# A change to a kernel

A Trainium2 kernel in raw Bass for eight cores. Each change is traced through the code before it is run; then its result is given, and at the end why.

## The inputs

From the reference program:

~~~python
D_MODEL = 1024
BATCH = 32
SEQ = 2048
DEPTH = 1
N_HEADS = 16
N_KV_HEADS = 4
HEAD_DIM = 64
D_ATTN = N_HEADS * HEAD_DIM
D_KV = N_KV_HEADS * HEAD_DIM
WINDOW = 128
BLOCK = 128
KSPAN = BLOCK + 2 * WINDOW
NEG_INF = -1e30
D_CONV = D_MODEL
CONV_WIDTH = 3
N_EXPERTS = 16
CAPACITY_FACTOR = 2
D_FF_EXPERT = 2048
DEEPNORM_ALPHA = (2.0 * DEPTH) ** 0.25
DEEPNORM_BETA = (8.0 * DEPTH) ** -0.25
LN_EPS = 1e-5
IN_SPLITS = (D_ATTN, D_KV, D_KV, D_CONV, D_CONV, D_CONV, D_MODEL, D_MODEL)
D_IN = sum(IN_SPLITS)
SPLIT_IDX = [int(c) for c in np.cumsum(IN_SPLITS)[:-1]]
def setup_inputs(seed: int = 0) -> dict:
    key = jax.random.key(seed)
    ks = jax.random.split(key, 18)
    f32 = jnp.float32
    nrm = lambda k, s: jax.random.normal(k, s, f32)
    L = DEPTH
    col_scale = np.ones((D_IN,), np.float32)
    col_scale[D_ATTN + D_KV:D_ATTN + 2 * D_KV] = DEEPNORM_BETA
    w_in = nrm(ks[3], (L, D_MODEL, D_IN)) * (D_MODEL ** -0.5) * jnp.asarray(col_scale)
    return {
        "x": nrm(ks[0], (BATCH, SEQ, D_MODEL)),
        "ln0_g": 1.0 + 0.02 * nrm(ks[1], (D_MODEL,)),
        "ln0_b": 0.02 * nrm(ks[2], (D_MODEL,)),
        "w_in": w_in,
        "conv_w": nrm(ks[4], (L, CONV_WIDTH, D_CONV)) * (CONV_WIDTH ** -0.5),
        "attn_sink": 0.5 * nrm(ks[5], (L, N_HEADS)),
        "w_attn_o": nrm(ks[6], (L, D_ATTN, D_MODEL)) * (D_ATTN ** -0.5) * DEEPNORM_BETA,
        "w_conv_o": nrm(ks[7], (L, D_CONV, D_MODEL)) * (D_CONV ** -0.5) * DEEPNORM_BETA,
        "w_out": nrm(ks[8], (L, D_MODEL, D_MODEL)) * (D_MODEL ** -0.5) * DEEPNORM_BETA,
        "ln1_g": 1.0 + 0.02 * nrm(ks[9], (L, D_MODEL)),
        "ln1_b": 0.02 * nrm(ks[10], (L, D_MODEL)),
        "w_router": nrm(ks[11], (L, D_MODEL, N_EXPERTS)) * (D_MODEL ** -0.5),
        "w_gate": nrm(ks[12], (L, N_EXPERTS, D_MODEL, D_FF_EXPERT)) * (D_MODEL ** -0.5),
        "w_up": nrm(ks[13], (L, N_EXPERTS, D_MODEL, D_FF_EXPERT)) * (D_MODEL ** -0.5),
        "w_down": nrm(ks[14], (L, N_EXPERTS, D_FF_EXPERT, D_MODEL)) * (D_FF_EXPERT ** -0.5) * DEEPNORM_BETA,
        "ln2_g": 1.0 + 0.02 * nrm(ks[15], (L, D_MODEL)),
        "ln2_b": 0.02 * nrm(ks[16], (L, D_MODEL)),
    }
~~~

## The kernel

This version passes the check below. Parts that the changes do not touch are left out, as marked.

~~~python
import numpy as np
import concourse.bass as bass
import concourse.mybir as mybir
from contextlib import ExitStack
from concourse.bass_utils import run_bass_kernel_spmd
F32 = mybir.dt.float32
BF16 = mybir.dt.bfloat16
I32 = mybir.dt.int32
U32 = mybir.dt.uint32
AF = mybir.ActivationFunctionType
ALU = mybir.AluOpType
D = 1024
SEQ = 2048
NT16 = SEQ // 128
NEXP = 16
CAP = 256
DFF = 2048
ALPHA = 2.0 ** 0.25
EPS = 1e-5
NCORES = 8
WBIG_COLS = 9728
OQ, OKV, OCONV, OE1, OE2, OWO = 0, 1024, 1536, 4608, 6656, 8704
NFS = 7
PPS = 27
def key_blocks(n):
    return [kb for kb in (n - 1, n, n + 1) if 0 <= kb < NT16]
class Program:
    def __init__(self, nseq):
        self.nseq = nseq
        self.steps = []
        self.seen = {}
        self.ordinal = {}
        self.held = {}
        self.bank_of = {}
        self.former = {}
        self.turn = {}
    def take(self, use, bank):
        self.bank_of[use] = bank
        self.former[use] = self.held.get(bank)
        self.held[bank] = use
    def next_bank(self, ring):
        i = self.turn.get(ring, 0)
        self.turn[ring] = i + 1
        return ring[i % len(ring)]
    def put(self, *st):
        k = st[0]
        self.seen[k] = self.seen.get(k, 0) + 1
        self.ordinal[st] = self.seen[k]
        self.steps.append(st)
        if k in ("q", "k", "v"):
            self.take(st + (0,), self.next_bank((0, 1, 2, 3)))
        elif k == "cv":
            self.take(st + (0,), st[4] if st[4] < 2 else 2 + (st[2] * 4 + st[3]) % 2)
        elif k == "p3":
            self.take(st + (0,), st[5])
        elif k == "qk":
            for kbi in range(len(key_blocks(st[2]))):
                self.take(st + (kbi,), self.next_bank((4, 5, 6)))
        elif k in ("pv", "otr", "xtr", "rt"):
            self.take(st + (0,), 7)
        elif k == "wo":
            self.take(st + (0,), 4)
            self.take(st + (1,), 5)
        elif k == "x1t":
            self.take(st + (0,), 6)
    def at(self, *st):
        return self.ordinal[st]
def spread(P, main, side):
    done = 0
    for i, st in enumerate(main):
        P.put(*st)
        upto = (i + 1) * len(side) // len(main)
        while done < upto:
            for x in side[done]:
                P.put(*x)
            done += 1
def order_of_work(nseq):
    P = Program(nseq)
    NJ = 2 * nseq
    def norm_out(s, t0, n, turn=None):
        side = [[("zl", s, t0), ("zl", s, t0 + 1)]]
        if turn is not None:
            side.append([("xr", turn, t0)])
        for t in range(t0, t0 + n + 1):
            last = t == t0 + n
            side.append([] if last else [("wo", s, t)])
            side.append([] if t == t0 else [("rt", s, t - 1)])
            side.append([] if t == t0 else [("ex", s, t - 1)])
            side.append([] if t == t0 else [("sm", s, t - 1)])
            if not last:
                side.append([("ln1b", s, t)])
                side.append([("xtr", turn, t)] if turn is not None else [])
                side.append([("x1b", s, t), ("x1t", s, t, 0)])
                side.append([("x1t", s, t, 1)] + ([("zl", s, t + 2)] if t + 2 < t0 + n else []))
                if turn is not None:
                    side.append([("xev", turn, t)] + ([("xr", turn, t + 1)] if t + 1 < t0 + n else []))
        return side
    def norm_in(s, t0, n):
        side = []
        for t in range(t0, t0 + n + 1):
            side.append([("ln0", s, t)] if t < t0 + n else [])
            side.append([])
            if t > t0:
                side.append([("ln0b", s, t - 1), ("x16", s, t - 1)] + ([("xl", s, t + 2)] if t + 2 < NT16 else []))
        return side
    def both(*sides):
        keyed = [(a + (b - a) * (i + 0.5) / len(x), g) for x, a, b in sides for i, g in enumerate(x)]
        return [g for _, g in sorted(keyed, key=lambda p: p[0])]
    def first_rows(t0, n):
        side = []
        for t in range(t0, t0 + n + 2):
            side.append([("xev", 0, t - 2)] if t >= t0 + 2 else [])
            side.append([("ln0", 0, t)] if t < t0 + n else [])
            if t0 < t <= t0 + n:
                side.append([("ln0b", 0, t - 1), ("x16", 0, t - 1)] + ([("xl", 0, t + 2)] if t + 2 < NT16 else []))
                side.append([("xtr", 0, t - 1)])
        return side
    def heads(s, n0, n1):
        side = []
        b0, b1 = 4 * n0, 4 * n1
        for b in range(b0, b1 + 3):
            if b < b1:
                side.append([("qk", s, b // 4, b % 4)])
            if b - 2 >= b0 and (b - 2) % 4 == 3:
                side.append([("otr", s, (b - 2) // 4)])
                side.append([("oev", s, (b - 2) // 4)])
            if b0 <= b - 1 < b1:
                side.append([("pv", s, (b - 1) // 4, (b - 1) % 4)])
                side.append([("on", s, (b - 1) // 4, (b - 1) % 4)])
        return side
    def load(p):
        if p < nseq * PPS:
            P.put("wl", p)
    def project(s, h):
        m = []
        for c in range(8):
            m += [("q", s, c, tg) for tg in (2 * h, 2 * h + 1)]
            if h == 1 and c % 4 == 3:
                m.append(("wl", s * PPS + 3 + c // 4))
        for j in range(2):
            m += [("k", s, j, tg) for tg in (2 * h, 2 * h + 1)]
        m += [("v", s, t) for t in range(8 * h, 8 * h + 8)]
        if h == 1:
            m.append(("wl", s * PPS + 5))
        return m
# ... lines 146 to 159 left out
    def merge(s, h):
        m = []
        for c in range(8):
            for tg in (2 * h, 2 * h + 1):
                m += [("p3", s, h, c, tg, i) for i in range(4)]
            p = s * PPS + 14 + 8 * h + c
            if p < nseq * PPS:
                m.append(("wl", p))
        return m
# ... lines 169 to 173 left out
        for st in g:
# ... lines 175 to 190 left out
        for st in x:
            P.put(*st)
    state = {"issued": 0}
    def want(i):
        while state["issued"] < min(NEXP * 8 - 4, i + 3):
            P.put("ml", state["issued"])
            state["issued"] += 1
# ... lines 198 to 224 left out
    def one_fin():
        i = ready.pop(0)
        if i % NT16 == 0:
            for m in range(NFS - 3):
                P.put("fl", i + m)
        if i % NT16 + NFS - 3 < NT16:
            P.put("fl", i + NFS - 3)
        if i >= 2:
            P.put("fo", i - 2)
        P.put("fs", i)
        if i >= 1:
            P.put("fc", i - 1)
# ... lines 237 to 249 left out
    while ready:
        one_fin()
    P.put("fc", nseq * NT16 - 1)
    P.put("fo", nseq * NT16 - 2)
    P.put("fo", nseq * NT16 - 1)
    return P
def build(nseq):
    NT = nseq * SEQ
    NJ = 2 * nseq
    NR = nseq * 16
    NG = NT // 8 // 128
    SOS = list(range(0, 256 * nseq, 512))
    nc = bass.Bass("TRN2", target_bir_lowering=False)
    P = order_of_work(nseq)
    at = P.at
    def din(name, shape, dt=F32):
        return nc.dram_tensor(name, shape, dt, kind="ExternalInput").ap()
# ... lines 267 to 279 left out
    out_d = nc.dram_tensor("out", [NT, D], F32, kind="ExternalOutput").ap()
    xn_d = nc.dram_tensor("xn_s", [NT, D], F32, kind="Internal").ap()
    x16_d = nc.dram_tensor("x16_s", [NT, D], BF16, kind="Internal").ap()
    x1b_d = nc.dram_tensor("x1b_s", [NT, D], BF16, kind="Internal").ap()
    acc_d = nc.dram_tensor("acc_s", [NT, D], F32, kind="Internal").ap()
    aff_d = nc.dram_tensor("aff_s", [64, SEQ], F32, kind="Internal").ap()
    ctx = ExitStack()
    ctx = ExitStack()
    with ctx:
        def sb(name, shape, dt):
            return ctx.enter_context(nc.sbuf_tensor("s_" + name, shape, dt))
        def sem(name):
            return ctx.enter_context(nc.semaphore(name))
# ... lines 293 to 315 left out
        ps_t = ctx.enter_context(nc.psum_tensor("p_ps", [128, 8, 512], F32))
        xnT = xnT_t[:, :].rearrange("p (c t) -> p c t", c=8)
        qv = bufQ_t[:, :].rearrange("p (n c t) -> p n c t", n=16, c=8)
        cvT = bufY_t[:, :].rearrange("p (h c t) -> p h c t", h=2, c=8)
        kT = kv_t[:, 0:4096].rearrange("p (c t) -> p c t", c=2)
# ... lines 321 to 335 left out
        turn_v = W_t[:, 5120:5376]
        turn_i = W_t[:, 5376:5632]
        both_v = W_t[:, 5632:5888].rearrange("p (a c) -> p a c", a=2)
        both_i = W_t[:, 5888:6144].rearrange("p (a c) -> p a c", a=2)
        pick = W_t[:, 2048:2176].rearrange("p (a c) -> p a c", a=2)
        best = W_t[:, 2176:2304].rearrange("p (a c) -> p a c", a=2)
        def Wf(off, n):
            return W_t[:, off:off + n]
        def Wb(off, n):
            return W_t[:, off:off + n].bitcast(BF16)
        def psb(b):
            return ps_t[:, b, :]
        def ps8b(b):
            return ps_t[:, b, :].bitcast(BF16).rearrange("p (c t) -> p c t", c=8)
        def xin(i):
            return Wf((i % 3) * 1024, 1024)
        def xn16(i):
            return Wb(3072 if i % 2 == 0 or i >= 16 else 5632, 512)
        def rows16(i):
            if i < 16:
                return xn16(i)
            return Wb(5632 if i % 16 < 8 else 3584 + (i % 2) * 512, 512)
        def out_area(i, off, n):
            t = bufQ_t if i % 16 < 8 else bufY_t
            o = (0 if i % 16 < 8 else 8192) + off
            return t[:, o:o + n]
        def zb(i):
            return out_area(i, (i % 2) * 2048, 2048).bitcast(F32)
        def x1T(i):
            return out_area(i, 4096, 2048).bitcast(F32).rearrange("p (c t) -> p c t", c=8)
        def x1b(i):
            return out_area(i, 6144 + (i % 2) * 1024, 1024)
        def merged(h):
            return (kv_t if h == 0 else bufY_t)[:, 0:8192].rearrange("p (c t) -> p c t", c=8)
        def expo(m):
            return Wf((m % 2) * 512, 512)
        def prob(m):
            return Wb(1024 + (m % 6) * 256, 256)
        def yatt(n):
            return Wb(2560 + (n % 2) * 512, 512)
        U0, YT = 3584, 5634
        def gate(i, a):
            return Wf(3584 + (2 * (i % 2) + a) * 512, 512)
        def fin(i):
            q = i % NFS
            if q == 0:
                return Wf(3072, 1024)
            if q < 3:
                return gb01[:, 1 + q, :]
            return bufQ_t[:, 8192 + (q - 3) * 2048:8192 + (q - 2) * 2048].bitcast(F32)
        def last_slot(i):
            if i < 2:
                v = xnT_t[:, i * 4096:(i + 1) * 4096]
            elif i == 2:
                v = emat_t[:, 0:4096]
            else:
                v = wo_t[:, 4096:8192]
            return v.rearrange("p (k f) -> p k f", k=8)
        def hlast(s):
            return bufQ_t[:, (s % 2) * 4096:(s % 2 + 1) * 4096].rearrange("p (c t) -> p c t", c=16)
        def ye(i):
            return Wf(1024 + (i % 2) * 1024, 1024)
        ex = sm_t[0:16, 0:128]
        rsm = sm_t[0:16, 128:256]
        affo = sm_t[0:16, 256:384]
        S = {}
        for n in ("pe_xtr pe_q pe_k pe_v pe_qk pe_pv pe_otr pe_p3 pe_cv pe_wo pe_x1t pe_rt pe_sm pe_tk pe_xgt pe_gu pe_dn "
                  "a_const a_x16 a_xev a_q a_exp a_oev a_ta a_tc a_cc a_cy a_x1b a_x1t a_ex a_val a_xgt a_gu a_dn a_f a_self "
                  "v_const v_mv0 v_c0 v_ln0 v_k v_v v_em v_on v_pa v_pc v_mg v_u v_cy v_z v_mv1 v_c1 v_ln1 v_aff v_idf v_idx v_xgt v_gu "
                  "v_fmv v_fce v_fin v_self "
                  "g_const g_rs0 g_rs1 g_ones g_rs g_self cgb cid x16s cst cstw cwo afs tk gb2s wds").split():
            S[n] = sem(n)
        wls = [sem("wl%d" % i) for i in range(3)]
        mls = [sem("ml%d" % i) for i in range(4)]
        wxs = [sem("wx%d" % i) for i in range(4)]
        xins = [sem("xin%d" % i) for i in range(3)]
        xrs = [sem("xr%d" % i) for i in range(2)]
        xns = [sem("xns%d" % i) for i in range(3)]
        xnr = [sem("xnr%d" % i) for i in range(2)]
        acs = [sem("acs%d" % i) for i in range(2)]
        x1s = [sem("x1s%d" % i) for i in range(2)]
        gas = [sem("ga%d" % i) for i in range(2)]
        scs = [sem("sc%d" % i) for i in range(2)]
        fls = [sem("fl%d" % i) for i in range(NFS)]
        fss = [sem("fs%d" % i) for i in range(NFS)]
        blk0, blk_group = {}, []
        for st in P.steps:
            if st[0] == "qk":
                blk0[st[1:]] = len(blk_group)
                blk_group += [at(*st)] * len(key_blocks(st[2]))
        def nth(st):
            if st[0] == "p3":
                return st[1] * 32 + st[2] * 16 + st[3] * 2 + st[4] % 2 + 1
            return st[1] * 32 + st[2] * 4 + st[3] + 1
        def emptied(use):
            st, sub = use[:-1], use[-1]
            k = st[0]
            if k == "cv":
# ... lines 434 to 436 left out
            if k == "qk":
                return S["a_exp"], blk0[st[1:]] + sub + 1
            if k == "pv":
                return S["v_on"], at("on", *st[1:])
            if k == "otr":
                return S["a_oev"], at("oev", *st[1:])
            if k == "xtr":
                return S["a_xev"], at("xev", *st[1:])
            if k == "rt":
                return S["v_aff"], at("sm", *st[1:])
            return {"q": S["a_q"], "k": S["v_k"], "v": S["v_v"], "wo": S["v_z"], "x1t": S["a_x1t"]}[k], at(*st)
        def bank(e, use):
            if P.former[use] is not None:
                e.wait_ge(*emptied(P.former[use]))
            return P.bank_of[use]
        def piece_user(p):
            s, i = divmod(p, PPS)
            if i < 2:
                return S["pe_q"], at("q", s, i * 4 + 3, 3)
            if i == 2:
                return S["pe_v"], at("v", s, 15)
            if i < 11:
                return S["pe_cv"], at("cv", s, i - 3, 3, 2)
            h, c = divmod(i - 11, 8)
            return S["pe_p3"], at("p3", s, h, c, 2 * h + 1, 3)
        def slot(p, n):
            return wsl_t[:, p % 3, 0:8 * n].rearrange("p (k f) -> p k f", k=8)
        def piece_in(p):
            return wls[p % 3], 16 * sum(2 if q % PPS >= 11 else 1 for q in range(p % 3, p + 1, 3))
        def mslot(m):
            t = wsl_t[:, m % 4, :] if m % 4 < 3 else wo_t[:, 0:4096]
            return t.rearrange("p (k f) -> p k f", k=8)
        def mpiece_in(m):
            return mls[m % 4], 16 * (m // 4 + 1)
        def group(e, out, pairs):
            n = len(pairs)
            ins = None
            for i, (l, r) in enumerate(pairs):
                ins = e.matmul(out, l, r, start=(i == 0), stop=(i == n - 1))
            return ins
        def pe(e):
            for st in P.steps:
                k = st[0]
                if k == "xtr":
                    s, t = st[1:]
                    i = s * 16 + t
                    if s == 0:
                        e.wait_ge(S["a_x16"], i + 1)
                    else:
                        e.wait_ge(xrs[t % 2], 16 * (8 * (s - 1) + t // 2 + 1))
                    if i == 0:
                        e.wait_ge(S["cid"], 16)
                    b = bank(e, st + (0,))
                    for c in range(8):
                        ins = e.transpose(ps8b(b)[:, c, :], rows16(i)[:, c * 128:(c + 1) * 128], identb[:, :])
                    ins.then_inc(S["pe_xtr"], 1)
                elif k == "q":
                    s, c, tg = st[1:]
                    p = s * PPS + c // 4
                    e.wait_ge(*piece_in(p))
                    e.wait_ge(S["a_xev"], s * 16 + tg * 4 + 4)
                    b = bank(e, st + (0,))
                    group(e, psb(b), [(slot(p, 512)[:, q, (c % 4) * 128:(c % 4 + 1) * 128], xnT[:, q, tg * 512:(tg + 1) * 512]) for q in range(8)]
                          ).then_inc(S["pe_q"], 1)
                elif k == "k":
                    s, j, tg = st[1:]
                    p = s * PPS + 2
                    e.wait_ge(*piece_in(p))
                    e.wait_ge(S["a_xev"], s * 16 + tg * 4 + 4)
                    b = bank(e, st + (0,))
                    group(e, psb(b), [(slot(p, 512)[:, q, j * 128:(j + 1) * 128], xnT[:, q, tg * 512:(tg + 1) * 512]) for q in range(8)]
                          ).then_inc(S["pe_k"], 1)
                elif k == "v":
                    s, t = st[1:]
                    e.wait_ge(S["a_xev"], s * 16 + t + 1)
                    b = bank(e, st + (0,))
                    group(e, ps_t[:, b, 0:256], [(xnT[:, q, t * 128:(t + 1) * 128], slot(s * PPS + 2, 512)[:, q, 256:512]) for q in range(8)]
                          ).then_inc(S["pe_v"], 1)
                elif k == "qk":
# ... lines 516 to 525 left out
                    for kbi, kb in enumerate(key_blocks(n)):
                        b = bank(e, st + (kbi,))
                        e.matmul(psb(b).rearrange("p (h t) -> p h t", h=4), kT[r0:r0 + 64, kc, kb * 128:(kb + 1) * 128],
                                 qv[r0:r0 + 64, n, c0:c0 + 4, :], start=True, stop=True).then_inc(S["pe_qk"], 1)
                elif k == "pv":
                    s, n, g = st[1:]
                    kbs = key_blocks(n)
# ... lines 533 to 540 left out
                    for r in range(4):
                        ins = group(e, ps_t[:, b, r * 65:r * 65 + 65], [(prob(b0 + i)[:, r * 128:(r + 1) * 128], vext[:, kb, g, :]) for i, kb in enumerate(kbs)])
                    ins.then_inc(S["pe_pv"], 1)
                elif k == "otr":
                    s, n = st[1:]
                    e.wait_ge(S["v_on"], at("on", s, n, 3))
                    b = bank(e, st + (0,))
                    for c in range(8):
                        ins = e.transpose(ps8b(b)[:, c, :], yatt(n)[:, c * 128:(c + 1) * 128], identb[:, :])
                    ins.then_inc(S["pe_otr"], 1)
                elif k == "cv":
# ... lines 552 to 557 left out
                elif k == "p3":
# ... lines 559 to 561 left out
                    if m == 1:
                        e.wait_ge(S["a_oev"], (s + 1) * 16)
                    if m == 3:
                        e.wait_ge(S["v_cy"], (s + 1) * 32)
                    b = bank(e, st + (0,))
                    w = slot(p, 512)[:, :, m * 128:(m + 1) * 128]
                    if m == 1:
                        group(e, psb(b).rearrange("p (n t) -> p n t", n=4), [(w[:, q, :], qv[:, tg * 4:tg * 4 + 4, q, :]) for q in range(8)]
                              ).then_inc(S["pe_p3"], 1)
                    elif m == 3:
# ... lines 572 to 574 left out
                elif k == "wo":
# ... lines 576 to 582 left out
                    ins.then_inc(S["pe_wo"], 1)
                elif k == "x1t":
                    s, t, a = st[1:]
                    i = s * 16 + t
# ... lines 587 to 590 left out
                    ins.then_inc(S["pe_x1t"], 1)
                elif k == "rt":
                    s, t = st[1:]
                    i = s * 16 + t
                    e.wait_ge(S["a_x1t"], 2 * i + 2)
                    b = bank(e, st + (0,))
                    group(e, ps_t[0:16, b, 0:128], [(wr_t[:, q, :], x1T(i)[:, q, :]) for q in range(8)]).then_inc(S["pe_rt"], 1)
                elif k == "sm":
                    s, t = st[1:]
                    i = s * 16 + t
                    e.wait_ge(S["a_ex"], i + 1)
                    e.matmul(ps_t[0:16, 7, 128:256], ones16[:, :], ex, start=True, stop=True).then_inc(S["pe_sm"], 1)
                elif k == "topk":
                    e.wait_ge(S["v_idf"], 1)
# ... lines 605 to 608 left out
                elif k == "xgt":
# ... lines 610 to 612 left out
                    if i == 1:
                        e.wait_ge(S["a_oev"], nseq * 16)
                        e.wait_ge(S["a_val"], 1)
                        e.wait_ge(S["v_idx"], 1)
# ... lines 617 to 623 left out
                    for c in range(8):
                        ins = e.transpose(ps8b(6 + j % 2)[:, c, :], xg[:, x % 2, j, c * 128:(c + 1) * 128], identb[:, :])
                    ins.then_inc(S["pe_xgt"], 1)
                elif k == "gu":
# ... lines 628 to 635 left out
                    for m, s_free in ((0, S["a_gu"]), (1, S["v_gu"])):
# ... lines 637 to 646 left out
                        if i == x * 16 * len(SOS) + 2 and x > 0:
                            e.wait_ge(S["a_dn"], x * NJ)
                        group(e, ps_t[:, b, 0:sn], [(wv[:, q, fc * 128:(fc + 1) * 128], xgT[:, q, so:so + sn]) for q in range(8)]
                              ).then_inc(S["pe_gu"], 1)
                elif k == "dn":
# ... lines 652 to 673 left out
        def act(e):
            n_self = 0
            for st in P.steps:
                k = st[0]
                if k == "x16":
# ... lines 679 to 687 left out
                    if s > 0 and t == 0:
                        e.wait_ge(S["v_cy"], s * 32)
                    e.activation(out=xn16(i), in_=xin(i), func=AF.Copy).then_inc(S["a_x16"], 1)
                elif k == "xev":
                    s, t = st[1:]
                    i = s * 16 + t
                    if s > 0 and t % 8 == 0:
                        e.wait_ge(S["pe_p3"], at("p3", s - 1, t // 8, 7, 1 + 2 * (t // 8), 3))
                    e.wait_ge(S["pe_xtr"], i + 1)
                    e.activation(out=xnT[:, :, t * 128:(t + 1) * 128], in_=ps8b(7), func=AF.Copy).then_inc(S["a_xev"], 1)
                elif k == "q":
                    s, c, tg = st[1:]
                    if at(*st) == 9:
                        e.wait_ge(S["cst"], 16 * 8)
                        e.activation(out=esink[:, :], in_=esink[:, :], func=AF.Exp).then_inc(S["a_const"], 1)
                    e.wait_ge(S["pe_q"], at(*st))
                    if s > 0 and c == 0 and tg == 0:
                        for a in range(2):
                            e.wait_ge(acs[a], 16 * (8 * (s - 1) + 4))
                            e.wait_ge(x1s[a], 16 * (8 * (s - 1) + 4))
                        e.wait_ge(S["pe_rt"], at("rt", s - 1, 7))
                    e.activation(out=qv[:, tg * 4:(tg + 1) * 4, c, :], in_=psb(P.bank_of[st + (0,)]).rearrange("p (n t) -> p n t", n=4),
                                 func=AF.Identity, scale=0.125).then_inc(S["a_q"], 1)
                elif k == "qk":
                    s, n, g = st[1:]
                    if n == 0 and g == 0:
                        for i in range(3):
                            e.wait_ge(xns[i], 16 * len(range(i, (s + 1) * 16, 3)))
                        e.wait_ge(S["a_x16"], (s + 1) * 16)
                    for kbi in range(len(key_blocks(n))):
                        m = blk0[(s, n, g)] + kbi
                        e.wait_ge(S["pe_qk"], m + 1)
                        if m >= 2:
                            e.wait_ge(S["v_em"], m - 1)
                        e.activation(out=expo(m), in_=psb(P.bank_of[st + (kbi,)]), func=AF.Exp).then_inc(S["a_exp"], 1)
                elif k == "oev":
                    s, n = st[1:]
                    e.wait_ge(S["pe_otr"], at("otr", s, n))
                    e.activation(out=qv[:, n, :, :], in_=ps8b(7), func=AF.Copy).then_inc(S["a_oev"], 1)
                elif k == "p3" and st[5] % 2 == 0:
                    s, h, c, tg, m = st[1:]
                    i = nth(st)
                    e.wait_ge(S["pe_p3"], at(*st))
                    if h == 0 and c == 0 and tg == 0:
                        e.wait_ge(S["v_cy"], (s + 1) * 32)
                    if i > 2:
                        e.wait_ge(S["v_mg"], i - 2)
                    e.activation(out=gate(i, m // 2), in_=psb(P.bank_of[st + (0,)]), func=AF.Tanh, scale=0.5).then_inc(S["a_ta" if m == 0 else "a_tc"], 1)
                elif k == "cv" and st[4] == 0:
                    s, c, tg, m = st[1:]
                    i = nth(st)
                    e.wait_ge(S["pe_cv"], at(*st))
                    if c == 0 and tg == 0:
                        e.wait_ge(S["v_mg"], s * 32)
                    if i > 3:
                        e.wait_ge(S["v_cy"], i - 3)
                    e.activation(out=Wf(U0 + 1 + tg * 512, 512), in_=psb(P.bank_of[st + (0,)]), func=AF.Copy).then_inc(S["a_cc"], 1)
                elif k == "cy":
                    s, c, tg = st[1:]
                    i = nth(st)
                    e.wait_ge(S["v_u"], i)
                    if i > 1:
                        e.wait_ge(S["v_cy"], i - 1)
                    e.activation(out=Wf(YT, 512), in_=Wf(U0 + tg * 512, 512), func=AF.Identity, scale=cw_t[:, c, 0:1]).then_inc(S["a_cy"], 1)
                elif k == "x1b":
                    s, t = st[1:]
                    i = s * 16 + t
                    e.wait_ge(S["v_ln1"], i + 1)
                    if i >= 2:
                        e.wait_ge(x1s[i % 2], 16 * (i // 2))
                    e.activation(out=x1b(i), in_=zb(i), func=AF.Copy).then_inc(S["a_x1b"], 1)
                elif k == "x1t":
                    s, t, a = st[1:]
                    i = s * 16 + t
                    e.wait_ge(S["pe_x1t"], at(*st))
                    if i > 0:
                        e.wait_ge(S["pe_rt"], i)
                    e.activation(out=x1T(i)[:, 4 * a:4 * a + 4, :], in_=psb(6).rearrange("p (c t) -> p c t", c=4), func=AF.Copy).then_inc(S["a_x1t"], 1)
                elif k == "ex":
                    s, t = st[1:]
                    i = s * 16 + t
                    e.wait_ge(S["pe_rt"], i + 1)
                    if i > 0:
                        e.wait_ge(S["v_aff"], i)
                    e.activation(out=ex, in_=ps_t[0:16, 7, 0:128], func=AF.Exp).then_inc(S["a_ex"], 1)
                elif k == "topk":
                    e.wait_ge(S["pe_tk"], 1)
                    e.activation(out=both_v, in_=ps_t[:, 0, 0:256].rearrange("p (a c) -> p a c", a=2), func=AF.Copy)
                    e.activation(out=both_i, in_=ps_t[:, 1, 0:256].rearrange("p (a c) -> p a c", a=2), func=AF.Copy).then_inc(S["a_val"], 1)
                elif k == "xgt":
                    x, j = st[1:]
                    if j % 2 == 0:
                        e.wait_ge(S["pe_xgt"], at(*st))
                        if j == 0 and x > 0:
                            e.wait_ge(S["pe_gu"], 2 * x * 16 * len(SOS))
                        e.activation(out=xgT[:, :, j * 128:(j + 1) * 128], in_=ps8b(6), func=AF.Copy).then_inc(S["a_xgt"], 1)
                elif k == "gu":
                    x, f, so = st[1:]
# ... lines 786 to 788 left out
                    if i > 2:
                        e.wait_ge(S["v_gu"], i - 2)
                    e.activation(out=Wf((i % 2) * 512, 512)[:, 0:sn], in_=ps_t[:, 2 * ((i - 1) % 2), 0:sn], func=AF.Silu).then_inc(S["a_gu"], 1)
                elif k == "dn":
                    x, j = st[1:]
# ... lines 794 to 798 left out
                    if i > 2:
                        e.wait_ge(scs[j % 2], 16 * ((i - 1) // 2))
                    e.activation(out=ye(j).rearrange("p (a f) -> p a f", a=2), in_=ps_t[:, b:b + 2, :], func=AF.Identity,
                                 scale=valT[:, half, col:col + 1]).then_inc(S["a_dn"], 1)
                elif k == "fs":
# ... lines 804 to 807 left out
                    if i >= 8:
                        e.wait_ge(S["v_fin"], i - 7)
                    e.activation(out=f, in_=f, func=AF.Identity, accum_out=st_t[:, q, 0:1]).then_inc(S["a_self"], 1)
                    n_self += 1
                    e.wait_ge(S["a_self"], n_self)
                    e.activation(out=Wb(4352, 512), in_=f, func=AF.Square, accum_out=st_t[:, q, 1:2]).then_inc(S["a_self"], 1)
                    n_self += 1
                    e.wait_ge(S["a_self"], n_self)
                    e.activation(out=st_t[:, q, 4:5], in_=st_t[:, q, 5:6], func=AF.Copy).then_inc(S["a_f"], 1)
        def dve(e):
            n_self = [0]
            def chain(ins):
                ins.then_inc(S["v_self"], 1)
                n_self[0] += 1
            def chained():
                e.wait_ge(S["v_self"], n_self[0])
            e.wait_ge(S["cgb"], 16)
            for st in P.steps:
# ... lines 826 to 846 left out
                elif k == "k":
# ... lines 848 to 859 left out
                    if s > 0 and j == 0 and tg == 0:
                        e.wait_ge(S["pe_wo"], at("wo", s - 1, 7))
                    e.tensor_copy(kT[:, j, tg * 512:(tg + 1) * 512], psb(P.bank_of[st + (0,)])).then_inc(S["v_k"], 1)
                elif k == "v":
                    s, t = st[1:]
                    e.wait_ge(S["pe_v"], at(*st))
                    e.tensor_copy(vext[:, t, :, 0:64], ps_t[:, P.bank_of[st + (0,)], 0:256].rearrange("p (g e) -> p g e", g=4)).then_inc(S["v_v"], 1)
                elif k == "qk":
                    s, n, g = st[1:]
                    for kbi, kb in enumerate(key_blocks(n)):
                        m = blk0[(s, n, g)] + kbi
                        e.wait_ge(S["a_exp"], m + 1)
                        if m >= 6:
                            e.wait_ge(S["pe_pv"], blk_group[m - 6])
                        e.tensor_tensor(out=prob(m).rearrange("p (h t) -> p h t", h=4), in0=expo(m).rearrange("p (h t) -> p h t", h=4),
                                        in1=emat[:, kb - n + 1, 4 * g:4 * g + 4, :], op=ALU.mult).then_inc(S["v_em"], 1)
                elif k == "on":
                    s, n, g = st[1:]
                    i = at(*st)
                    den = den_t[:, i % 2, 0:4]
                    rden = den_t[:, i % 2, 4:8]
                    ov = ps_t[:, 7, 0:260].rearrange("p (h e) -> p h e", h=4)
                    e.wait_ge(S["pe_pv"], at("pv", s, n, g))
                    if i == 1:
                        e.wait_ge(S["v_const"], 1)
                    if i > 8:
                        e.wait_ge(S["pe_otr"], (i - 1) // 4 - 1)
                    chain(e.tensor_tensor(out=den, in0=ov[:, :, 64], in1=esink[:, 4 * g:4 * g + 4], op=ALU.add))
                    chained()
                    chain(e.reciprocal(out=rden, in_=den))
                    chained()
                    e.tensor_tensor(out=yatt(n)[:, g * 256:(g + 1) * 256].rearrange("p (h e) -> p h e", h=4), in0=ov[:, :, 0:64],
                                    in1=rden.unsqueeze(2).to_broadcast([128, 4, 64]), op=ALU.mult).then_inc(S["v_on"], 1)
                elif k == "p3" and st[5] % 2 == 1:
                    s, h, c, tg, m = st[1:]
                    i = nth(st)
                    g = gate(i, m // 2)
                    e.wait_ge(S["a_ta" if m == 1 else "a_tc"], i)
                    e.wait_ge(S["pe_p3"], at(*st))
                    e.scalar_tensor_tensor(out=g, in0=g, scalar=1.0, in1=psb(P.bank_of[st + (0,)]), op0=ALU.add, op1=ALU.mult
                                           ).then_inc(S["v_pa" if m == 1 else "v_pc"], 1)
                    if m == 3:
                        e.wait_ge(S["v_pa"], i)
                        e.wait_ge(S["v_pc"], i)
                        if c == 0 and tg == 0:
                            e.wait_ge(S["pe_pv"], at("pv", s, 15, 3))
                        e.tensor_tensor(out=merged(h)[:, c, (tg % 2) * 512:(tg % 2 + 1) * 512], in0=gate(i, 0), in1=gate(i, 1), op=ALU.add
                                        ).then_inc(S["v_mg"], 1)
                elif k == "cv" and st[4] == 1:
# ... lines 909 to 916 left out
                    u = Wf(U0 + 1 + tg * 512, 512)
                    e.tensor_tensor(out=u, in0=u, in1=psb(P.bank_of[st + (0,)]), op=ALU.mult).then_inc(S["v_u"], 1)
                elif k == "cvo":
                    s, c, tg = st[1:]
# ... lines 921 to 937 left out
                    e.tensor_tensor(out=cvT[:, tg // 2, c, (tg % 2) * 512:(tg % 2 + 1) * 512], in0=yt,
                                    in1=psb(P.bank_of[("cv", s, c, tg, 2, 0)]), op=ALU.mult).then_inc(S["v_cy"], 1)
                elif k == "wo":
                    s, t = st[1:]
# ... lines 942 to 946 left out
                    e.scalar_tensor_tensor(out=z.rearrange("p (a f) -> p a f", a=2), in0=z.rearrange("p (a f) -> p a f", a=2), scalar=ALPHA,
                                           in1=ps_t[:, 4:6, :], op0=ALU.mult, op1=ALU.add).then_inc(S["v_z"], 1)
                    e.wait_ge(S["v_z"], i + 1)
                    e.bn_stats(out=st_t[:, q, 0:6], in_=z[:, 0:512])
# ... lines 951 to 964 left out
                elif k == "sm":
                    s, t = st[1:]
                    i = s * 16 + t
                    e.wait_ge(S["pe_sm"], i + 1)
                    chain(e.reciprocal(out=rsm, in_=ps_t[0:16, 7, 128:256]))
                    chained()
                    if i > 0:
# ... lines 972 to 1004 left out
                elif k == "xgt":
                    x, j = st[1:]
                    if j % 2 == 1:
                        e.wait_ge(S["pe_xgt"], at(*st))
                        if j == 1 and x > 0:
                            e.wait_ge(S["pe_gu"], 2 * x * 16 * len(SOS))
                        e.tensor_copy(xgT[:, :, j * 128:(j + 1) * 128], ps8b(7)).then_inc(S["v_xgt"], 1)
                elif k == "gu":
                    x, f, so = st[1:]
# ... lines 1014 to 1163 left out
        def sp(e):
            e.dma_start(out=gb01[:, 0:2, :], in_=gb_d[:, 0:2 * D].rearrange("p (a d) -> p a d", a=2)).then_inc(S["cgb"], 16)
            for st in P.steps:
                k = st[0]
                if k == "xl":
# ... lines 1169 to 1173 left out
                    if s > 0 and t == 0:
                        e.wait_ge(S["pe_otr"], at("otr", s - 1, 15))
                    e.dma_start(out=xin(i), in_=x_d[i * 128:(i + 1) * 128, :]).then_inc(xins[i % 3], 16)
                    if i == 7:
                        for dst, src in ((gb01[:, 2:4, :], gb_d[:, 2 * D:4 * D].rearrange("p (a d) -> p a d", a=2)), (identf[:, :], ident_d),
                                         (wr_t[:, :, :], wr_d.rearrange("p (k e) -> p k e", k=8)),
                                         (cw_t[:, :, :], cw_d.rearrange("p (c w) -> p c w", c=8)), (esink[:, :], sink_d), (ones16[:, :], ones_d),
                                         (offs_t[0:64, :], offs_d), (offs_t[64:128, :], offs_d)):
                            e.dma_start(out=dst, in_=src).then_inc(S["cst"], 16)
                elif k == "x16":
                    s, t = st[1:]
                    i = s * 16 + t
                    e.wait_ge(S["v_ln0"], i + 1)
                    e.dma_start(out=xn_d[i * 128:(i + 1) * 128, :], in_=xin(i)).then_inc(xns[i % 3], 16)
                    if s > 0:
                        e.wait_ge(S["a_x16"], i + 1)
                        e.dma_start(out=x16_d[i * 128:(i + 1) * 128, :], in_=xn16(i)).then_inc(S["x16s"], 16)
                elif k == "xr":
                    s, t = st[1:]
                    i = s * 16 + t
                    e.wait_ge(S["x16s"], 16 * (i - 15))
                    if t == 0:
                        e.wait_ge(S["v_cy"], s * 32)
                        e.wait_ge(S["pe_xtr"], s * 16)
                    elif t < 8:
                        e.wait_ge(S["pe_xtr"], i)
                    elif t < 10:
                        e.wait_ge(S["v_mg"], s * 32)
                    else:
                        e.wait_ge(S["pe_xtr"], i - 1)
                    e.dma_start(out=rows16(i), in_=x16_d[i * 128:(i + 1) * 128, :]).then_inc(xrs[t % 2], 16)
                elif k == "zl":
                    s, t = st[1:]
                    i = s * 16 + t
                    e.wait_ge(xns[i % 3], 16 * (i // 3 + 1))
                    if t % 8 < 2:
                        e.wait_ge(S["pe_p3"], at("p3", s, t // 8, 7, 1 + 2 * (t // 8), 3))
                    else:
                        e.wait_ge(acs[i % 2], 16 * (i // 2))
                        e.wait_ge(S["pe_x1t"], 2 * (i - 1))
                        e.wait_ge(S["a_x1b"], i - 1)
                    e.dma_start(out=zb(i), in_=xn_d[i * 128:(i + 1) * 128, :]).then_inc(xnr[i % 2], 16)
                elif k == "x1b":
                    s, t = st[1:]
                    i = s * 16 + t
                    e.wait_ge(S["v_ln1"], i + 1)
                    e.dma_start(out=acc_d[i * 128:(i + 1) * 128, :], in_=zb(i)).then_inc(acs[i % 2], 16)
                    e.wait_ge(S["a_x1b"], i + 1)
                    e.dma_start(out=x1b_d[i * 128:(i + 1) * 128, :], in_=x1b(i)).then_inc(x1s[i % 2], 16)
                elif k == "sm":
                    s, t = st[1:]
                    i = s * 16 + t
                    e.wait_ge(S["v_aff"], i + 1)
                    e.dma_start(out=aff_d[s * 16:(s + 1) * 16, t * 128:(t + 1) * 128], in_=affo).then_inc(S["afs"], 16)
                elif k == "topk":
                    e.wait_ge(S["afs"], 16 * nseq * 16)
                    for i in range(3):
                        e.wait_ge(xns[i], 16 * len(range(i, nseq * 16, 3)))
                    e.wait_ge(S["pe_pv"], at("pv", nseq - 1, 15, 3))
                    for h in range(2):
                        e.dma_start(out=aff_all[64 * h:64 * h + 64, :], in_=aff_d[:, h * 1024:(h + 1) * 1024]).then_inc(S["tk"], 16)
                    e.dma_start(out=gb2, in_=gb_d[:, 4 * D:6 * D].rearrange("p (a d) -> p a d", a=2)).then_inc(S["gb2s"], 16)
                elif k == "fl":
                    i = st[1]
                    if i % NT16 == 0:
                        for z in range(2):
                            e.wait_ge(scs[z], 16 * ((NEXP - 1) * nseq + i // NT16 + 1))
                    if i == 0:
                        e.wait_ge(S["pe_dn"], (NEXP - 1) * NJ)
# ... lines 1243 to 1245 left out
                elif k == "fo":
                    i = st[1]
                    e.wait_ge(S["v_fin"], i + 1)
                    e.dma_start(out=out_d[i * 128:(i + 1) * 128, :], in_=fin(i)).then_inc(fss[i % NFS], 16)
            nf = nseq * NT16
            for z in range(NFS):
                e.wait_ge(fss[z], 16 * len(range(z, nf, NFS)))
# ... lines 1253 to 1259 left out
def _alibi_table():
    slopes = (2.0 ** (-8.0 * np.arange(1, 17) / 16)).astype(np.float64)
    j = np.arange(128)[:, None]
    i = np.arange(128)[None, :]
    E = np.zeros((128, 3, 16, 128), np.float32)
    for typ, dist in enumerate((128 + i - j, np.abs(i - j), 128 + j - i)):
        valid = dist <= 128
        for h in range(16):
            E[:, typ, h, :] = np.where(valid, np.exp(-slopes[h] * dist), 0.0)
    return E.reshape(128, -1)
# ... lines 1270 to 1309 left out
_NC_CACHE = {}
def kernel(**inputs):
    x = np.asarray(inputs["x"], np.float32)
    B = x.shape[0]
# ... lines 1314 to 1327 left out
~~~

## The check

Each version is built for the chip and then run in the instruction-level simulator with its race detector on. The run must end, and the outputs must be finite and agree with the reference within bounds. A version can fail by a data race, a semaphore race, a deadlock, NaN or inf, wrong values, a read of memory that it has not written, or a refusal by the build. The simulator fills memory that was never written with NaN and refuses most reads of bytes that still belong to an earlier tile.

## Change 1, to the kernel above

~~~diff
--- before.py
+++ after.py
@@ -48,15 +48,17 @@
         self.ordinal[st] = self.seen[k]
         self.steps.append(st)
         if k in ("q", "k", "v"):
-            self.take(st + (0,), self.next_bank((0, 1, 2, 3)))
+            self.take(st + (0,), self.next_bank((0, 1, 2)))
         elif k == "cv":
-            self.take(st + (0,), st[4] if st[4] < 2 else 2 + (st[2] * 4 + st[3]) % 2)
+            self.take(st + (0,), 1 if st[4] == 1 else 2 * (st[3] % 2))
         elif k == "p3":
             self.take(st + (0,), st[5])
         elif k == "qk":
             for kbi in range(len(key_blocks(st[2]))):
                 self.take(st + (kbi,), self.next_bank((4, 5, 6)))
-        elif k in ("pv", "otr", "xtr", "rt"):
+        elif k in ("pv", "otr"):
+            self.take(st + (0,), self.next_bank((3, 7)))
+        elif k in ("xtr", "rt"):
             self.take(st + (0,), 7)
         elif k == "wo":
             self.take(st + (0,), 4)
@@ -80,7 +82,7 @@
     def norm_out(s, t0, n, turn=None):
         side = [[("zl", s, t0), ("zl", s, t0 + 1)]]
         if turn is not None:
-            side.append([("xr", turn, t0)])
+            side.append([("xr", turn, 0 if t0 == 0 else 9)])
         for t in range(t0, t0 + n + 1):
             last = t == t0 + n
             side.append([] if last else [("wo", s, t)])
@@ -90,10 +92,14 @@
             if not last:
                 side.append([("ln1b", s, t)])
                 side.append([("xtr", turn, t)] if turn is not None else [])
-                side.append([("x1b", s, t), ("x1t", s, t, 0)])
-                side.append([("x1t", s, t, 1)] + ([("zl", s, t + 2)] if t + 2 < t0 + n else []))
+                side.append([])
+                side.append([("x1t", s, t, 0)])
                 if turn is not None:
-                    side.append([("xev", turn, t)] + ([("xr", turn, t + 1)] if t + 1 < t0 + n else []))
+                    side.append([("xev", turn, t)])
+                    ahead = t + 1 if t0 == 0 else t + 2
+                    side[-1] += [("xr", turn, ahead)] if ahead <= 8 or 9 < ahead < NT16 else []
+                side.append([("x1t", s, t, 1)])
+                side.append([("x1b", s, t)] + ([("zl", s, t + 2)] if t + 2 < t0 + n else []))
         return side
     def norm_in(s, t0, n):
         side = []
@@ -354,7 +360,7 @@
         def rows16(i):
             if i < 16:
                 return xn16(i)
-            return Wb(5632 if i % 16 < 8 else 3584 + (i % 2) * 512, 512)
+            return Wb(5632 if i % 16 < 9 else 3584 + (i % 2) * 512, 512)
         def out_area(i, off, n):
             t = bufQ_t if i % 16 < 8 else bufY_t
             o = (0 if i % 16 < 8 else 8192) + off
@@ -723,7 +729,7 @@
                 elif k == "oev":
                     s, n = st[1:]
                     e.wait_ge(S["pe_otr"], at("otr", s, n))
-                    e.activation(out=qv[:, n, :, :], in_=ps8b(7), func=AF.Copy).then_inc(S["a_oev"], 1)
+                    e.activation(out=qv[:, n, :, :], in_=ps8b(P.bank_of[("otr", s, n, 0)]), func=AF.Copy).then_inc(S["a_oev"], 1)
                 elif k == "p3" and st[5] % 2 == 0:
                     s, h, c, tg, m = st[1:]
                     i = nth(st)
@@ -878,7 +884,7 @@
                     i = at(*st)
                     den = den_t[:, i % 2, 0:4]
                     rden = den_t[:, i % 2, 4:8]
-                    ov = ps_t[:, 7, 0:260].rearrange("p (h e) -> p h e", h=4)
+                    ov = ps_t[:, P.bank_of[("pv", s, n, g, 0)], 0:260].rearrange("p (h e) -> p h e", h=4)
                     e.wait_ge(S["pe_pv"], at("pv", s, n, g))
                     if i == 1:
                         e.wait_ge(S["v_const"], 1)
@@ -1195,9 +1201,9 @@
                     if t == 0:
                         e.wait_ge(S["v_cy"], s * 32)
                         e.wait_ge(S["pe_xtr"], s * 16)
-                    elif t < 8:
+                    elif t < 9:
                         e.wait_ge(S["pe_xtr"], i)
-                    elif t < 10:
+                    elif t < 11:
                         e.wait_ge(S["v_mg"], s * 32)
                     else:
                         e.wait_ge(S["pe_xtr"], i - 1)
~~~

### Trace

1. The hunks, in order.
- Ring for q/k/v: banks (0,1,2), formerly 0 to 3.
- cv: m=1 to bank 1, m=0 and m=2 both to bank `2 * (st[3] % 2)`.
- pv and otr: ring (3,7). xtr and rt keep 7.
- norm_out start: first xr is row 0 for t0=0, row 9 for t0=8.
- norm_out body: order is now x1t 0, xev with xr, x1t 1, then x1b with zl. xr runs one row ahead for t0=0 (to row 8), two ahead for t0=8 (rows 10 to 15). Touches `xrs[t % 2]`.
- `rows16`: row 8 moves to W_t 5632; rows 9 to 15 alternate 3584 and 4096.
- oev and on: read banks through `P.bank_of`.
- SP xr waits: thresholds shift from 8/10 to 9/11.

2. Ring (0,1,2). The PE takes `b = bank(e, st + (0,))`, and the readers of q, k and v use `P.bank_of`. `former` comes from `held`, so a use of bank 2 after a cv or p3 waits for that former user's reader. Nothing names bank 3 for q/k/v any more. Closed by `e.wait_ge(*emptied(P.former[use]))`.

3. cv banks. For tg=0: m=0 bank 0, m=1 bank 1, m=2 bank 0. For tg=1: 2, 1, 2. Could m=2 overwrite an unread m=0? If they are put in that order, m=2's former user is m=0 of the same tg, or a later taker of that bank, and the wait follows. The readers, `psb(P.bank_of[st + (0,)])` on ACT and `P.bank_of[("cv", s, c, tg, 2, 0)]` on DVE, follow the map. Could a cycle form? m=0 of tg=2 waits for the cvo of tg=0, whose right neighbour needs u of tg=1, issued earlier. The cv branch of `emptied` and `convolve` are left out, so exact step order is not visible; no printed line shows a cycle.

4. pv and otr in banks 3 and 7. In heads, trip b=5 puts qk block 5, then otr(0), oev(0), then pv block 4, on block 4. pv blocks 0 to 3 take 3,7,3,7; otr(0) takes 3, pv block 4 takes 7. otr(0)'s former is pv block 2, whose `v_on` is earlier in the steps; pv block 4's former is pv block 3, also earlier. No cycle. The new operands `ps8b(P.bank_of[("otr", s, n, 0)])` and `ov` read the bank written. Bank 3 passes to p3 m=3 through `former`, whose pv or otr branch of `emptied` is printed.

5. Bank 7 with rt and sm. sm writes columns 128:256 with no take of its own. Does another use of bank 7 fall between rt and sm in norm_out? Per trip the groups are wo, rt, ex, sm, ln1b, xtr, x1t 0, xev, x1t 1, x1b; from the second trip on, xtr comes after sm and waits `v_aff`, while the next rt waits `a_xev`. Closed within this side list.

6. Moved x1b. ACT x1b needs `v_ln1`, and x1s of row i-2. SP `zl` of t+2 follows x1b of t and waits `acs`, `pe_x1t` at 2(i-1) and `a_x1b` at i-1, all produced by row i-2 or before. x1t 1 needs bank 6 emptied by x1t 0's ACT copy, which is earlier on ACT. xev stands between on ACT, waiting on an xtr that PE issues earlier. No cycle.

7. xr buffers. Rows issued by norm_out(0,8): 0, then 1 to 8. By norm_out(8,8): 9, then 10 (at t=8), 11 (t=9), up to 15 (t=13); t=14 gives 16, refused. Each row once, in order. Slots: rows 0 to 8 at 5632, with `e.wait_ge(S["pe_xtr"], i)`, so row 7 is transposed before row 8 overwrites it. Row 9 at 4096, row 10 at 3584, both after `v_mg` reaches s*32, which frees the gate area. Row 11 at 4096 waits `pe_xtr` at i-1, so row 9 is transposed. Bytes are safe.

8. xr semaphores. The increment is `.then_inc(xrs[t % 2], 16)` and the reader is `e.wait_ge(xrs[t % 2], 16 * (8 * (s - 1) + t // 2 + 1))`. For s=1, row 8 waits xrs[0] at 80 and row 10 at 96. Can the load of row 10 be in flight while row 8's is not known to have landed?

In the code before, row 10 was in the last branch and waited `pe_xtr` at i-1 = 25, counting row 8's transpose (the 25th), which itself waited for row 8's load. Now row 10 has `t < 11`, so it waits only x16s and `v_mg` at 32. Row 8's transpose is not among these.

9. Indirect orders on the SP stream. After xr 8 the SP work is: x1b(7); x16 of row 15 of the next sequence, waiting `v_ln0` and `a_x16`; sm(7), waiting `v_aff`; zl 8 and zl 9, waiting the last p3 of the sequence; xr 9; then xr 10. sm(7) on PE follows xtr of row 7, since that xtr is in trip t=7 and sm(7) in the closing trip. xtr of row 8 is put in the t=8 trip of the next norm_out, after wo(8), so none of these waits includes it. x1b(8) stands after xr 10 in the new order. The only printed consumer of xrs[0] is that xtr. Thus SP may issue row 10 with no completion of row 8 established.

10. Consequence. Both loads add 16 to xrs[0] in shares of engine completions. The Trainium skill's page on DMA states that two DMAs in flight sharing one semaphore can fill each other's count, and that completion on one issuing engine is not FIFO. So PE's wait for 80 can be met by increments of row 10 while part of row 8 is missing. SP program order does not repair this.

11. Is row 9 alike? It shares xrs[1] with row 7. sm(7) on SP waits `v_aff`, which needs PE's sm(7), after PE's xtr of row 7, after row 7's load. Ordered. Row 8 against row 6: xr 8 waits `pe_xtr` through row 7. Row 11 against row 9: `pe_xtr` at i-1 covers row 9. Row 12 covers row 10. Only the pair 8 and 10 is open, once per turn.

12. Does the path run? It needs a second sequence per core. BATCH is 32 and NCORES is 8, which gives four if whole sequences are divided evenly; `kernel` is partly left out, so the size the check builds is not printed. With one sequence `turn` is None throughout and the pair never appears.

13. Weighing. Bank moves and the reordering close. The remaining fault is the wait on xrs[0] for row 8, which row 10's increments can meet. It is structural, independent of values. Landing of row 8 late enough to spoil data is unlikely, so a detector report of the semaphore is the forecast form, ahead of stale data.

Verdict before the run: it fails with a semaphore race (chance of passing: 20 in 100).

### Result

The version failed with a semaphore race.

~~~text
SemaphoreRace: PE (I-4989) waits for semaphore $192 xr0 >= 80, which can be met by SP (I-59896) (incremented it to 80) and also by SP (I-59918) (incremented it to 96): on hardware the wait may pass after either.
~~~

## Trying a fix

Steps 8 to 10 found it: PE's wait for xr0 >= 80 is for row 8 of `s = 1`, and SP's increment to 96 is row 10's load. Row 10 must again wait for row 8's transpose; narrowing `elif t < 11:` sends it to `pe_xtr` at `i - 1`.

~~~diff
--- before.py
+++ after.py
@@ -1204,5 +1204,5 @@
                     elif t < 9:
                         e.wait_ge(S["pe_xtr"], i)
-                    elif t < 11:
+                    elif t < 10:
                         e.wait_ge(S["v_mg"], s * 32)
                     else:
~~~

For row 10, `i - 1` is 16s + 9, the count that row 8's transpose gives, so row 8's load has landed before row 10's is issued. The `v_mg` wait of row 9 stands earlier on SP and still frees slot 3584. The xtr of row 8 is put before xr 10, so no cycle is seen. The risk is a second fault, in left-out lines or the moved x1b, that the first report hid. Chance of passing: 82 in 100.

The patched version passed the check.

The run confirms that the `pe_xtr` wait removes the report and that no second fault shows in this check; the patched version was not run on a chip. It is a cure: row 8's load has landed before row 10's is issued. It gives up the overlap of row 10's load with row 8's load and transpose, though their slots differ. Separate semaphores for the two rows, at `xrs` with its wait and increment, would allow it.

## Why change 1 failed

Every load of a turned row increments `xrs[t % 2]`, while rows 8 and 10 now have different slots, so freedom of the slot no longer orders one load after the other. Before the change, `pe_xtr` at i-1 protected the count as well as the bytes.

The rule is the message's, and the Trainium skill's DMA page supplies the mechanism: each engine adds its own share, so shares of a later DMA can fill an earlier one's count. A chip could therefore transpose a partly landed row 8; that harm was not run.

The trace in hindsight. The forecast before the change was right. Steps 8 to 10 decided it: they name xrs[0], 80 and 96, as the message does, and the lost `pe_xtr` wait, which the message does not name.

Step 9 is false in "The only printed consumer of xrs[0] is that xtr": row 10's transpose, for one, waits on it too, at 96. What holds is that, among the transposes, only row 8's waits for 80.

Step 12's doubt is settled: xr loads ran, so the checked build had more than one sequence. Step 3 rested partly on left-out lines; the patched version, which leaves the banks of the change alone, bears out those maps in the simulator only.

To carry over. When DMA loads are issued further ahead or their slots regrouped, recheck each completion semaphore: a next load that increments it and that the wait for the previous one does not count must be ordered after that wait, or after the increments which that wait counts, that is, after the previous load has landed. It must also be ordered after the last reader of its slot.
